# A change to a kernel

A Trainium2 kernel in raw Bass. Each change is traced through the code before it is run; then its result is given, and at the end why.

## The inputs

From the reference program:

~~~python
D_MODEL = 2048
BATCH = 1
SEQ = 256
DEPTH = 1
D_RNN = 2048
RNN_HEADS = 16
RNN_BLOCK = D_RNN // RNN_HEADS
CONV_WIDTH = 4
LRU_C = 8.0
MLA_HEADS = 16
Q_LORA = 512
KV_LORA = 512
QK_NOPE = 128
QK_ROPE = 64
V_HEAD = 128
ROPE_THETA = 10000.0
Q_BLOCK = 128
PEER_HEADS = 8
N_KEYS = 128
N_EXPERTS = N_KEYS * N_KEYS
D_KEY = 256
PEER_TOPK = 16
PEER_CHUNK = 128
DN_ALPHA = (2.0 * DEPTH) ** 0.25
DN_BETA = (8.0 * DEPTH) ** -0.25
LN_EPS = 1e-5
RMS_EPS = 1e-6
IN_WIDTHS = (D_RNN, D_RNN, Q_LORA, KV_LORA, QK_ROPE, D_MODEL, D_MODEL)
IN_COLS = sum(IN_WIDTHS)
IN_SPLITS = tuple(int(v) for v in np.cumsum(IN_WIDTHS)[:-1])
kernel_name = "hybrid_rglru_mla_peer_deepnorm_adaln"
~~~

## The kernel

This version passes the check below. Parts that the changes do not touch are left out, as marked.

~~~python
import math
from contextlib import ExitStack
import numpy as np
import concourse.bass as bass
from concourse import mybir
F32 = mybir.dt.float32
F32R = mybir.dt.float32r
U32 = mybir.dt.uint32
I32 = mybir.dt.int32
ALU = mybir.AluOpType
ACT = mybir.ActivationFunctionType
AX_X = mybir.AxisListType.X
P = 128
D = 2048
S = 256
NT = S // P
KT = D // P
# ... lines 18 to 22 left out
PH, NK, TOPK = 8, 128, 16
# ... lines 24 to 27 left out
GELU_C, GELU_S = 0.044715, 2.0 * math.sqrt(2.0 / math.pi)
# ... lines 29 to 33 left out
UNIT = 2048
RING = 4
B_QC, B_KVC, B_XR, B_G, B_G2, B_RNN, B_MLA, B_O, B_WQ, B_END = 0, 1, 2, 10, 12, 18, 22, 26, 30, 34
# ... lines 37 to 39 left out
GROUP = 4
FRONT, ARENA = 20480, 32520
K_ID, K_MASK, K_ROT, K_IOTA, K_INVF, K_ONES, K_END = 0, 128, 512, 640, 656, 657, 785
# ... lines 43 to 66 left out
def layouts(a):
    w_in, w_ada = a["w_in"][0], a["w_ada"][0]
    first = w_ada[:, :2 * D].reshape(2, RING, 2, P, 2, 4, 512).transpose(5, 0, 1, 3, 2, 4, 6)
# ... lines 70 to 74 left out
    out = {
# ... lines 76 to 81 left out
        "w_uqr": uq[:, :, :, NOPE:].transpose(1, 0, 2, 3).reshape(P, LT * HEADS * ROPE),
        "w_uq_h": uq[:, :, :, :NOPE].transpose(2, 1, 0, 3).reshape(HEADS * P, LT * NOPE),
        "w_uk_h": ukv[:, :, :, :NOPE].transpose(2, 1, 0, 3).reshape(HEADS * P, LT * NOPE),
        "w_uv_p": ukv[:, :, :, NOPE:].reshape(LT, P, HEADS // 2, 2 * VH).transpose(2, 1, 0, 3).reshape(HEADS // 2 * P, LT * 2 * VH),
        "w_rg": gates.transpose(1, 0, 3, 2, 4).reshape(4 * 2 * P, 4 * P),
        "keysT": a["peer_keys"][0].transpose(2, 0, 1).reshape(P, 2 * NK),
# ... lines 88 to 95 stand in the diff
    def __init__(self, eng, sem):
        self.eng, self.sem, self.base, self.n = eng, sem, 0, 0
    def do(self, ins):
        ins.then_inc(self.sem, 1)
        self.n += 1
        return ins
    def wait(self):
        self.eng.wait_ge(self.sem, self.base + self.n)
    def enter(self, i, first, per):
        self.kept, self.per = self.base + self.n, per
        self.base, self.n = i * per + (self.kept - first * per), 0
    def leave(self, rounds):
        assert self.n == self.per, (self.n, self.per)
        self.base, self.n = self.kept + rounds * self.per, 0
def build(nc, t, out):
    with ExitStack() as ctx:
        def sem(name):
            return ctx.enter_context(nc.semaphore(name))
        with nc.sbuf_tensor("front", [P, FRONT], F32) as front, nc.sbuf_tensor("arena", [P, ARENA], F32) as arena:
# ... lines 115 to 118 left out
        ps = ctx.enter_context(nc.psum_tensor("ps", [P, 8, 512], F32))
        R_RING, R_MODS, R_PADA = 0, 8192, 16384
        R_HT, R_WORK, R_HG, R_G, R_OT, R_SM = 0, 4096, 14336, 18432, 26624, 30720
        def at(off, n):
            return arena[:, off:off + n]
        def infront(off, n):
            return front[:, off:off + n]
# ... lines 126 to 128 left out
        def small(n):
            sm[0] += n
            assert sm[0] <= ARENA
            return sm[0] - n
        ring = [infront(R_RING + UNIT * s, UNIT) for s in range(RING)]
        ring3 = [r.rearrange("p (t c) -> p t c", t=4) for r in ring]
        mods = [infront(R_MODS + D * i, D) for i in range(4)]
        pada = [infront(R_PADA + D * i, D) for i in range(2)]
# ... lines 137 to 142 left out
        ident = cst[:, K_ID:K_ID + P]
# ... lines 144 to 160 left out
        o_bn = [small(24) for _ in range(NT)]
        bn6 = [at3(o, 4, 6) for o in o_bn]
        mv2, rstd2 = (at3(small(2 * NT), NT, 2) for _ in range(2))
        shift2 = at(small(NT), NT)
        mv, rstd, shift = ([v[:, T, :] for T in range(NT)] for v in (mv2, rstd2, shift2.unsqueeze(2)))
        zraw = at(small(8), 8)
# ... lines 167 to 173 stand in the diff
        qcT, kvT = at3(W, LT, S), at3(W + 1024, LT, S)
        cosT, sinT, krT = (at(W + o, S) for o in (2048, 2304, 2560))
        qkn = [at(W + 2816 + 2 * S * i, 2 * S) for i in range(2)]
        uqr = at3(R_G, LT, HEADS * ROPE)
        o_qr, o_qrs = R_G + 4096, R_G + 6144
        vv = [at3(R_OT + S * h, NT, VH) for h in range(HEADS)]
# ... lines 180 to 207 left out
        h2 = [at(W + 2 * D + D * i, D) for i in range(NT)]
# ... lines 209 to 215 left out
        tops, topi, topf = tk_at(2 * TOPK), tk_at(2 * TOPK).bitcast(U32), tk_at(2 * TOPK)
# ... lines 217 to 226 left out
            return fresh[:, 3072:4096], (split["hg"][:, 3072:4096] if i < 26 else fresh[:, 0:1024])
        def by_tile(part):
            return part.rearrange("p (k s) -> p k s", k=KT)
# ... lines 230 to 236 stand in the diff
        ln1 = [at(R_HG, D), at(R_HG + D, D)]
        ln2 = [at(R_G + 2 * D, D), at(R_OT, D)]
        ln_t = at(R_OT + D, D)
        norm_rows = arena[0:4, R_G + 2 * D:R_G + 3 * D]
        zeros = colA
# ... lines 242 to 248 stand in the diff
        in_ring = [sem(f"in_ring{i}") for i in range(RING)]
        in_head = [sem(f"in_head{i}") for i in range(2)]
# ... lines 251 to 258 left out
        in_ada = [sem(f"in_ada{i}") for i in range(3)]
        in_ada2 = [sem(f"in_ada2_{i}") for i in range(4)]
# ... lines 261 to 269 stand in the diff
        acc_ok, modc_done, hT_ok = (sem(n) for n in ("acc_ok", "modc_done", "hT_ok"))
        unit_used, out_act, out_dve = (sem(n) for n in ("unit_used", "out_act", "out_dve"))
# ... lines 272 to 278 left out
        mod_done, mod_ok, mix_ok, mix_t, mix_hi = (sem(n) for n in ("mod_done", "mod_ok", "mix_ok", "mix_t", "mix_hi"))
        var_ok, std1_ok, h2T_done, h2T_out = (sem(n) for n in ("var_ok", "std1_ok", "h2T_done", "h2T_out"))
        sc_done, sc_out, stage_ok, best_ok, gexp_ok, topk_ok, zero_ok = (sem(n) for n in (
            "sc_done", "sc_out", "stage_ok", "best_ok", "gexp_ok", "topk_ok", "zero_ok"))
        shift_ok, norm_ok, norm1_ok = sem("shift_ok"), sem("norm_ok"), sem("norm1_ok")
        decay_ok = sem("decay_ok")
# ... lines 285 to 290 stand in the diff
            return ps[:, 2 * (b % 2):2 * (b % 2) + 2, :]
        @block.sync
        def _(sp):
            sp.dma_start(at(o_par, P + 24 + 6 * KT), t["par"]).then_inc(in_par, 16)
            def ada(j, i, first):
                for s in range(RING):
                    if not first:
                        sp.wait_ge(ada_used, i * 8 + (16 * j + 2 * (s - 3)))
                    sp.dma_start(ring[s], t["ada_first"][bass.ds(i * (RING * P) + (8 * j + s) * P, P), :]).then_inc(in_ring[s], 16)
# ... lines 300 to 303 left out
            for j in range(4):
                if j == 0:
                    ada(0, 0, True)
                    sp.dma_start(at(R_HT, KT * S), t["xT"]).then_inc(in_xT, 16)
                with sp.Fori(1 if j == 0 else 0, 2) as i:
                    ada(j, i, False)
                for c, b in enumerate((B_QC, B_KVC, B_XR)):
                    if j >= 2:
                        sp.wait_ge(unit_used, 3 * j - 5 + c)
# ... lines 313 to 318 left out
            def units(w, g, b):
                for s in range(RING):
                    sp.wait_ge(unit_used, b * RING + (s - 3))
                    sp.dma_start(ring[s], t[w][bass.ds(g * (RING * P) + s * P, P), :]).then_inc(in_ring[s], 16)
            sp.dma_start(at(R_G, LT * HEADS * ROPE), t["w_uqr"]).then_inc(in_uqr, 16)
            sp.wait_ge(ada_used, 2 * ADA_UNITS)
            for s in range(RING):
                sp.dma_start(ring[s][:, 0:1024], half_unit(1, s)).then_inc(in_ring[s], 16)
# ... lines 327 to 335 left out
            def unit_load(b, s):
                sp.wait_ge(unit_used, 4 * b + s - 3)
                sp.dma_start(ring[s], input_unit(b, s)).then_inc(in_ring[s], 16)
# ... lines 339 to 368 left out
            sp.dma_start(at3(W, NT, D), t["x"][0].rearrange("(t p) c -> p t c", p=P)).then_inc(in_x2, 16)
# ... lines 370 to 372 left out
            sp.wait_ge(unit_used, 4 * (B_RNN + 4))
            for i, n in enumerate(("ln1_g", "ln1_b")):
                sp.dma_start(ln1[i], bass.AP(t[n].tensor, t[n].offset, [[0, P], [1, D]])).then_inc(in_ln1, 16)
            with sp.Fori(0, 4) as g:
                units("w_o_u", g, g + B_O)
            def query_weights(u, landed):
                sp.dma_start(wslot[u], t["peer_wq_u"][u * P:(u + 1) * P, :]).then_inc(landed, 16)
            sp.wait_ge(slo_ok, 16)
            query_weights(9, in_wq[9])
            for s in range(RING):
                sp.wait_ge(unit_used, 4 * B_WQ + s - 3)
# ... lines 384 to 390 left out
            sp.wait_ge(unit_used, 4 * B_WQ + 5)
            query_weights(15, in_wq[15])
            for s in range(RING):
                sp.wait_ge(unit_used, 4 * B_WQ + s + 6)
# ... lines 395 to 402 left out
            sp.wait_ge(in_out, 64 * NT)
        @block.gpsimd
        def _(pool):
# ... lines 406 to 420 left out
            for e in range(TOPK):
                s = first_u[e]
                if e == 0:
                    pool.wait_ge(topk_ok, 1)
                elif s == 2 and e < 4:
                    pool.wait_ge(dots_done, 2 * GROUP)
                elif s in first_u[:e]:
# ... lines 428 to 504 stand in the diff
                return pe.matmul(o, l, r, start=start, stop=stop, skip_group_check=True, **k)
            pe.wait_ge(in_cst, 16)
            def unit(b, s):
                o = psblock(b).rearrange("p b (h c) -> p (b h) c", h=2)
                pe.wait_ge(in_ring[s], 16 * (b + SLOT_BASE))
                w = ring[s][:, 0:1024].rearrange("p (t c) -> p t c", t=4)
# ... lines 511 to 514 left out
                last.then_inc(unit_used, 1)
# ... lines 516 to 529 left out
            def early_unit(j, c):
# ... lines 531 to 537 left out
                last.then_inc(unit_used, 1)
# ... lines 539 to 553 left out
            mm(ps[:, 4, 0:S], cst[:, K_ROT:K_ROT + P], krraw, True, True).then_inc(krot_done, 1)
# ... lines 555 to 641 left out
            def head_unit(b, s):
# ... lines 643 to 649 left out
                for k in range(4):
# ... lines 651 to 656 left out
                    for T in range(NT if b >= B_G else 0):
                        rows, ot = slice(T * P, (T + 1) * P), psblock(b)[:, T, :]
# ... lines 659 to 689 left out
            def split_blocks(b0, src, evac, ready, first=0, rounds=2, between=None, behind=None):
                hi, lo = by_tile(src[0]), by_tile(src[1])
                with pe.Fori(first, rounds) as g:
                    for k2 in range(2):
# ... lines 694 to 697 left out
                        for s in range(RING):
# ... lines 699 to 702 left out
                            for k in range(4):
                                kt = 4 * s + k
                                start, end = kt == 0, kt == KT - 1
                                for T in range(NT):
                                    rows = slice(T * P, (T + 1) * P)
# ... lines 708 to 713 left out
            def modulation(ch):
                pe.wait_ge(col_ok, 6 if ch == 3 else 5)
                if ch:
                    pe.wait_ge(mod_ok, ch)
                for kt in range(KT):
                    last = mm(ps[:, 4 + kt // 4, kt % 4 * P:(kt % 4 + 1) * P],
                              arena[:, o_mod + (2 + ch) * KT + kt:o_mod + (2 + ch) * KT + kt + 1].to_broadcast([P, P]), ident, True, True)
                last.then_inc(mod_done, 1)
# ... lines 722 to 725 left out
            def branch_blocks(first, rounds, between=None):
                split_blocks(B_G2, S_HT, lambda g, k: pe.wait_ge(out_act, g * 2 + (B_G2 + k - 1)),
                             first=first, rounds=rounds, between=between, ready=lambda s: pe.wait_ge(slo_ok, s + 1))
            def attended_blocks(first, rounds, behind):
                split_blocks(B_MLA, S_OT, lambda g, k: pe.wait_ge(out_dve, g * 2 + (5 + k)),
                             first=first, rounds=rounds, ready=lambda s: pe.wait_ge(slo_ok, 12), behind=behind)
            def output_blocks(first, rounds, behind=None):
                split_blocks(B_O, S_MIX, lambda g, k: pe.wait_ge(out_dve, g * 2 + (9 + k)),
                             first=first, rounds=rounds, ready=lambda s: pe.wait_ge(slo_ok, 12 + s + 1), behind=behind)
# ... lines 735 to 780 left out
            def query_unit(u, half=(0, 1, 2, 3), depth=(0, 1, 2, 3)):
# ... lines 782 to 787 left out
                else:
                    pe.wait_ge(in_ring[s], 16 * (B_WQ + SLOT_BASE))
# ... lines 790 to 802 left out
            def first_half(m, s):
                if m == 0:
                    pe.wait_ge(in_ring[s], 16 * (B_WQ + SLOT_BASE))
# ... lines 806 to 810 left out
            def first_scores(m):
                pe.wait_ge(*((half_ok, 1) if m == 0 else (out_act, B_RNN + 1)))
                mm(ps[:, 2 + m, 0:P], qT[0][:, m, 0:P], keysT[:, m, :], True, True).then_inc(score0_done, 1)
# ... lines 814 to 842 left out
            query_unit(0, (2, 3)).then_inc(unit_used, 1)
            for s in range(1, RING):
                query_unit(s, (2, 3)).then_inc(unit_used, 1)
            for b in range(1, 4):
                pe.wait_ge(*((stage_ok, 2) if b == 1 else (out_act, B_RNN + b)))
                for s in range(RING):
                    query_unit(RING * b + s).then_inc(unit_used, 1)
                    if s == 0:
# ... lines 851 to 872 stand in the diff
                for j in range(4):
                    last = mm(ps[:, j, :], ident[0:4, n:n + 1].to_broadcast([4, P]), norm_rows[:, j * 512:(j + 1) * 512], True, True)
                last.then_inc(rows_ok, 1)
            pe.wait_ge(zero_ok, 1)
            for T in range(NT):
                pe.wait_ge(*((out_act, B_RNN + 5) if T == 0 else (mod_ok, 4)))
# ... lines 879 to 885 stand in the diff
                    for n in range(4):
                        products(PH + n, T)
                        row_broadcast(n)
                with pe.Fori(1 if T == 0 else PH + 4, (T + 1) * PH - 1) as H:
                    products(H, T)
                if T == 0:
                    products(PH - 1, T, end=True)
# ... lines 893 to 900 stand in the diff
            A = act.activation
            act.dma_start(cst, t["cst"]).then_inc(in_cst, 16)
            pos = t["positions"]
            act.dma_start(pt[0].bitcast(I32), bass.AP(pos.tensor, pos.offset, [[0, P], [1, S]])).then_inc(in_pos, 16)
            act.wait_ge(in_par, 16)
            A(sigc, colB[:, 0:16], ACT.Sigmoid).then_inc(sigc_ok, 1)
            act.wait_ge(y_need, 1)
            A(lt[1], lt[0], ACT.Exp, scale=-1.0).then_inc(y_ok, 1)
            act.wait_ge(r_ok, 1)
            A(pt[3], pt[2], ACT.Sin).then_inc(sin_ok, 1)
            A(pt[4], pt[2], ACT.Sin, scale=0.5).then_inc(sin_ok, 1)
            def latent(b, off, bank):
                act.wait_ge(unit_used, 10 + b)
                A(at(off, 1024), ps[:, bank:bank + 2, :].rearrange("p b c -> p (b c)"), ACT.Copy).then_inc(out_act, 1)
# ... lines 915 to 917 left out
            A(krraw, ps[:, 4, 0:S], ACT.Copy).then_inc(kr_out, 1)
            def channels_out(b, off, func=ACT.Copy):
                act.wait_ge(unit_used, 4 * (b + 1))
# ... lines 921 to 924 left out
            for i in range(2):
                act.wait_ge(ssq_done, i + 1)
                A(rs2[i], ps[:, 6 + i, 0:S], ACT.Sqrt, bias=eps_rms, scale=1.0 / RANK).then_inc(std_ok, 1)
            act.wait_ge(hT_ok, KT)
            A(S_HT[0], at(S_HT[2], KT * S), ACT.Copy).then_inc(shi_ok, 1)
            for g in range(4):
                act.wait_ge(q_done, g + 1)
                A(at(o_qr + 512 * g, 512), ps[:, 4 + g, :], ACT.Copy).then_inc(q_out, 1)
            def head_weight(i):
# ... lines 934 to 937 left out
                else:
                    act.wait_ge(unit_used, 4 * b + s - 1 if i > 1 else 4 * B_XR + 5)
# ... lines 940 to 945 left out
                A(wh[1], ring[s][:, 1024:2048], ACT.Copy).then_inc(whi_ok, 1)
            head_weight(0)
            head_weight(1)
            act.wait_ge(unit_used, 4 * (B_XR + 2))
            A(infront(GR + 512, 512), ps[:, 3, :], ACT.Copy).then_inc(out_act, 1)
            def output(h):
                act.wait_ge(h_o, h + 1)
                A(at(R_OT + S * h, S), ps[:, 7, S:2 * S], ACT.Copy).then_inc(h_oout, 1)
            def probabilities(h):
# ... lines 955 to 957 left out
                A(at(W + 4736, 3 * P), ps[:, 6, 0:3 * P], ACT.Copy).then_inc(h_tout, 1)
            def gate_out(g, k):
# ... lines 960 to 963 left out
                act.sem_inc(gates_out, 1)
            def recurrence(g):
# ... lines 966 to 975 left out
                A(at(GT, 1024), at(GT, 1024), ACT.Sigmoid, scale=GELU_S).then_inc(gelu_ok, 1)
                act.wait_ge(tanh_ok, g + 1)
                A(infront(TP, 1024), infront(TP, 1024), ACT.Sqrt).then_inc(sqrt_ok, 1)
                if g == 3:
                    act.wait_ge(unit_used, 4 * B_SPLIT + 26)
# ... lines 981 to 983 left out
            for h in range(HEADS):
# ... lines 985 to 991 left out
                A(qkn[h % 2], ps[:, 4, :], ACT.Copy).then_inc(h_qkout, 1)
                act.wait_ge(h_v, h + 1)
                A(at3(R_OT + S * (h - h % 2), 2, S)[:, :, h % 2 * VH:(h % 2 + 1) * VH], ps[:, 7, 0:2 * VH].rearrange("p (a c) -> p a c", a=2), ACT.Copy).then_inc(h_vout, 1)
# ... lines 995 to 1005 left out
                A(sc[:, P:3 * P], sc[:, P:3 * P], ACT.Exp, bias=snm[:, 1:2], scale=SM_SCALE, accum_out=ssum[:, 1:2]).then_inc(h_exp, 1)
# ... lines 1007 to 1015 left out
            def high(src):
                A(src[0], at(src[2], KT * S), ACT.Copy).then_inc(shi_ok, 1)
            def weight(g, b, s):
                act.wait_ge(in_ring[s], g * 32 + 16 * (b + SLOT_BASE))
                act.wait_ge(unit_used, g * 8 + (4 * b + s - 1))
                A(whi[s % 2], ring[s], ACT.Copy).then_inc(whi_ok, 1)
# ... lines 1022 to 1036 left out
            def branch_gate(g, b):
                k = b % 2
                act.wait_ge(unit_used, g * 8 + 4 * (b + 1))
                if b == B_G2:
                    act.wait_ge(mod_used, 4 * KT)
                A(arena[:, bass.ds(g * 2048 + (R_G + 2048 + 1024 * k), 1024)],
                  ps[:, 2 * k:2 * k + 2, :].rearrange("p b c -> p (b c)"), ACT.Sigmoid).then_inc(out_act, 1)
            act.wait_ge(wlo_ok, 4 * (B_G2 - B_SPLIT) + 2)
# ... lines 1045 to 1051 stand in the diff
            modulation(1)
            def mixed_high(j):
                act.wait_ge(mix_t, j + 1)
                A(split["w1"][:, 1024 * j:1024 * (j + 1)], ps[:, 4 + 2 * (j % 2):6 + 2 * (j % 2), :].rearrange("p b c -> p (b c)"), ACT.Copy).then_inc(mix_hi, 1)
# ... lines 1056 to 1074 left out
            def norm(T, c, n):
                act.wait_ge(shift_ok, n)
                x = x1[T][:, 512 * c:512 * (c + 1)]
                A(x, x, ACT.Identity, bias=shift[T], scale=rstd[T][:, 1:2]).then_inc(norm_ok, 1)
# ... lines 1079 to 1090 left out
            def stage_scores(H, ahead):
                A(stage, arena[:, bass.ds(H * (2 * NK) + (R_OT + ahead * 2 * NK), 2 * NK)], ACT.Copy).then_inc(stage_ok, 1)
            def gate_exp(H, ahead):
                act.wait_ge(best_ok, H + (ahead + 1))
                A(gexp, best, ACT.Exp, bias=negbest, accum_out=gsum).then_inc(gexp_ok, 1)
            def query(b):
                k = b % 2
                act.wait_ge(unit_used, 4 * (B_WQ + b + 1))
                if b >= 2:
                    act.wait_ge(sc_done, b - 1)
                A(at(R_G + KT * S + 1024 * k, 1024), ps[:, 2 * k:2 * k + 2, :].rearrange("p b c -> p (b c)"), ACT.Copy).then_inc(out_act, 1)
            def scores_out(b):
# ... lines 1103 to 1110 stand in the diff
                for i in range(GROUP):
                    last = A(arena[:, bass.ds(H * TOPK + (o_gate + n * GROUP + i), 1)], zs[:, c0 + i:c0 + i + 1], ACT.Copy, scale=zg[:, c0 + i:c0 + i + 1])
                last.then_inc(a_ok, 1)
            def diagonals(H, q):
                act.wait_ge(a_ok, H * (TOPK // GROUP) + (q + 3))
# ... lines 1116 to 1122 stand in the diff
                return A(qT[0][:, m, 0:P], ps[:, m, 0:P], ACT.Copy)
            def first_stage(m):
                act.wait_ge(score0_done, m + 1)
                A(stage[:, m * NK:(m + 1) * NK], ps[:, 2 + m, 0:NK], ACT.Copy).then_inc(stage_ok, 1)
# ... lines 1127 to 1137 left out
            A(qT[0][:, 0:2, P:2 * P], ps[:, 0, :].rearrange("p (m s) -> p m s", m=2)[:, :, P:2 * P], ACT.Copy).then_inc(half_ok, 1)
            gate_exp(0, 0)
            act.sem_inc(a_ok, 2)
            act.wait_ge(unit_used, 4 * (B_WQ + 1))
            A(at(R_G + KT * S + 512, 512), ps[:, 1, :], ACT.Copy).then_inc(out_act, 1)
            scores_out(0)
# ... lines 1144 to 1182 stand in the diff
                A(rstd[T][:, 0:1], mv[T][:, 1:2], ACT.Sqrt, bias=eps_ln).then_inc(std1_ok, 1)
            last = NT * PH - 1
# ... lines 1185 to 1218 stand in the diff
            me = Chain(dve, dve_s)
            V = dve
            TT, TS, STT = V.tensor_tensor, V.tensor_scalar, V.scalar_tensor_tensor
            me.do(V.memset(eps_rms, RMS_EPS))
            me.do(V.memset(eps_ln, LN_EPS))
# ... lines 1224 to 1229 left out
            def softplus():
# ... lines 1231 to 1234 left out
                dve.sem_inc(y_need, 1)
# ... lines 1236 to 1256 left out
            def angles():
# ... lines 1258 to 1267 left out
                c1 = 6.28125
# ... lines 1269 to 1277 left out
                dve.sem_inc(r_ok, 1)
# ... lines 1279 to 1515 left out
            def last_rows(g, i):
                dve.wait_ge(in_ada2[i % 4], g * 32 + (3 * 64 + 16 * (i // 4 + 1)))
                dve.wait_ge(mod_used, g * 8 + (7 * KT + i))
                STT(last_part, ada_raw2[i % 4], cact[:, bass.ds(g * 8 + i, 1)], last_part, ALU.mult, ALU.add).then_inc(mod_used, 1)
# ... lines 1520 to 1569 left out
            def joined_affine(g, i):
                if i == 1:
                    mixed_low(3)
                if i == 2:
                    dve.wait_ge(in_ln1, 32)
                    dve.wait_ge(mod_ok, 3)
# ... lines 1576 to 1599 left out
            def last_stats(T):
# ... lines 1601 to 1605 left out
                V.bn_aggr(mv[T], bn6[T][:, :, :]).then_inc(var_ok, 1)
            def last_scale(T):
# ... lines 1608 to 1610 left out
                TS(shift[T], mv[T][:, 0:1], rstd[T][:, 1:2], -1.0, ALU.mult, ALU.mult).then_inc(shift_ok, 1)
            dve.wait_ge(unit_used, 4 * B_WQ)
# ... lines 1613 to 1615 left out
            dve.sem_inc(out_dve, 1)
# ... lines 1617 to 1621 left out
            for c in range(2):
                dve.wait_ge(h2T_done, c + 1)
                for a in range(4):
                    kt = 4 * c + a
                    last = TS(hT[:, kt, 0:P], ps[:, 4 + c, a * P:(a + 1) * P], g_col[:, kt:kt + 1], b_col[:, kt:kt + 1], ALU.mult, ALU.add)
                last.then_inc(h2T_out, 1)
            for c in range(4):
                xs = x1[1][:, 512 * c:512 * (c + 1)]
# ... lines 1630 to 1636 stand in the diff
            pairs = [(cand.rearrange("p a b -> p (a b)"), best, bestj)]
            def hold():
                me.wait()
                dve.sem_inc(dve_gate, 1)
# ... lines 1641 to 1655 left out
            def top_halves(H):
                if isinstance(H, int) and H == 0:
                    for a in range(2):
                        dve.wait_ge(stage_ok, a + 1)
                        dve.sem_inc(dve_gate, 1)
                        top16(halves[a:a + 1])
                else:
# ... lines 1663 to 1673 stand in the diff
            def experts(H):
                me.wait()
                me.do(TS(ranki[:, 0:TOPK], bestj, 4, None, ALU.logical_shift_right))
                me.do(TS(ranki[:, TOPK:], bestj, 15, None, ALU.bitwise_and))
                me.wait()
                me.do(V.tensor_copy(rankf, ranki))
# ... lines 1680 to 1688 left out
                STT(arena[:, bass.ds(H * TOPK + o_idx, TOPK)].bitcast(U32), keyf[:, 0:TOPK], float(NK), keyf[:, TOPK:], ALU.mult, ALU.add
                    ).then_inc(topk_ok, 1)
# ... lines 1691 to 1703 left out
            dve.wait_ge(h2T1_out, 6)
            V.memset(zeros, 0.0).then_inc(zero_ok, 1)
# ... lines 1706 to 1716 stand in the diff
                TT(u, u, z, ALU.mult).then_inc(z_ok, 1)
            for e in range(TOPK):
                s, q = first_u[e], e // GROUP
                if e % GROUP == 0:
                    dve.wait_ge(a_ok, q + 1)
                dve.wait_ge(in_u[s], 16 * (first_u[:e + 1].count(s)))
                V.tensor_tensor_reduce(uslot[s], uslot[s], h2[0], 1.0, 0.0, ALU.mult, ALU.add, zraw[:, e % 8:e % 8 + 1]).then_inc(dots_done, 1)
                if e % GROUP == GROUP - 1:
# ... lines 1725 to 1741 stand in the diff
                    cs = slice(512 * c, 512 * (c + 1))
                    me.do(STT(x1[T][:, cs], x1[T][:, cs], mv[T][:, 0:1], ln2[0][:, cs], ALU.subtract, ALU.mult))
                    if c == 0:
                        dve.wait_ge(std1_ok, T + 3)
                        me.do(V.reciprocal(rstd[T][:, 1:2], rstd[T][:, 0:1]))
                    me.wait()
                    STT(x1[T][:, cs], x1[T][:, cs], rstd[T][:, 1:2], ln2[1][:, cs], ALU.mult, ALU.add).then_inc(ln2_ok, 1)
            def residual_of(T, cs):
                me.wait()
                me.do(STT(x1[T][:, cs], x1[T][:, cs], ALPHA, h2[T][:, cs], ALU.mult, ALU.add))
                me.wait()
                me.do(V.bn_stats(bn6[T][:, cs.start // 512, :], x1[T][:, cs]))
            def chunk(c):
# ... lines 1755 to 1761 stand in the diff
                    gated_sum(0, c)
                me.wait()
                dve.sem_inc(rows_need, 1)
            def norm_row(n, op):
                dve.wait_ge(rows_ok, n + 1)
                for T in range(NT):
                    me.do(TT(x1[T], x1[T], ps[:, 0:4, :].rearrange("p b c -> p (b c)"), op))
                me.wait()
                dve.sem_inc(rows_need, 1)
            def first_stats():
                for c in range(4):
                    residual_of(0, chunk(c))
                me.wait()
                V.bn_aggr(mv[0], bn6[0][:, :, :]).then_inc(var_ok, 1)
            def first_rows():
                dve.wait_ge(ln2_rows_ok, 2)
                normalized(0)
# ... lines 1779 to 1798 stand in the diff
            me.wait()
            V.bn_aggr(mv[1], bn6[1][:, :, :]).then_inc(var_ok, 1)
            normalized(1)
INPUTS = ("x", "c", "positions", "w_ada", "b_ada", "w_in", "conv_w", "conv_b", "w_rg_a", "b_rg_a", "w_rg_x", "b_rg_x",
          "rg_lambda", "w_rnn_out", "q_norm_g", "w_uq", "kv_norm_g", "w_ukv", "w_mla_out", "w_o", "ln1_g", "ln1_b",
# ... lines 1804 to 1815 left out
~~~

## The check

Each version is built for the chip and then run in the instruction-level simulator with its race detector on. The run must end, and the outputs must be finite and agree with the reference within bounds. A version can fail by a data race, a semaphore race, a deadlock, NaN or inf, wrong values, a read of memory that it has not written, or a refusal by the build. The simulator fills memory that was never written with NaN and refuses most reads of bytes that still belong to an earlier tile. The race detector takes semaphore waits and drains, with what follows from them, as order. Queue order serves between TensorE's matmuls and transposes, except in the row-tile case below; on another engine it does not order a compute instruction's write after an earlier compute instruction's read, whatever the distance. It also counts as data races, when nothing orders them, two engines on one PSUM bank and 32-partition quadrant, reads included; two matmuls from different row tiles of one tiling mode into one bank and quadrant; and two Pool instructions in which different Q7 cores both read or both write the same 16 partitions, the cores being counted from each operand's start partition. A wait on an engine's compute instruction covers its earlier compute instructions. Most reads of SBUF or PSUM bytes last written under another tensor's name are refused, padding included.

## Change 1, to the kernel above

~~~diff
--- before.py
+++ after.py
@@ -88,8 +88,9 @@
     }
     for n in ("w_rnn_out", "w_mla_out", "w_o", "peer_wq"):
         out[n + "_u"] = unit_rows(a[n][0], wide)
-    for n in ("ln1_g", "ln1_b", "ln2_g", "ln2_b", "peer_u", "peer_v"):
+    for n in ("ln1_g", "ln1_b", "ln2_g", "ln2_b"):
         out[n] = a[n]
+    out["peer_uv"] = np.concatenate([a["peer_u"][0], a["peer_v"][0]], axis=1).reshape(-1, D)
     return {n: np.ascontiguousarray(v) for n, v in out.items()}
 DOTS_STEPS, TOPK_STEPS = 12, 25
 class Chain:
@@ -167,7 +168,7 @@
         zu = at(small(8), 8)
         zg = at(small(8), 8)
         zs = at(small(8), 8)
-        idxu, idxv = (at(small(8), 8).bitcast(U32) for _ in range(2))
+        idx = at(small(16), 16).bitcast(U32)
         o_gate = small(NT * EXPERTS)
         o_idx = small(NT * EXPERTS)
         W = R_WORK
@@ -230,7 +231,7 @@
         whi = [split["pada"][:, UNIT * i:UNIT * (i + 1)] for i in range(2)]
         wlo = [split["ring"][:, UNIT * i:UNIT * (i + 1)] for i in range(RING)]
         reused = [pada[1], mods[0], at(R_G, D), at(R_G + D, D)]
-        wslot = ring + [pada[0]] + reused + [at(R_G + 3 * D, D), mods[3]] + reused + [pada[0]]
+        wslot = ring + [pada[0]] + reused + [at(R_G + 3 * D, D), infront(R_MODS + 3 * D, D)] + reused + [pada[0]]
         wslot3 = [w.rearrange("p (t c) -> p t c", t=4) for w in wslot]
         ln_cols = colA[:, 0:2 * KT]
         g_col, b_col = colA[:, 32:32 + KT], colA[:, 48:48 + KT]
@@ -242,7 +243,10 @@
         zeros4 = zeros.unsqueeze(1).to_broadcast([P, 4, P])
         qT = [at3(R_G + KT * S + 1024 * i, 4, S) for i in range(2)]
         uslot = [at(R_HG, D), at(R_HG + D, D), mods[1], mods[2]] + ring
-        vslot = [at(R_G + 3 * D, D)] + reused + [pada[0], at(R_HT, D), at(R_HT + D, D)]
+        gate2 = at(R_G + 3 * D, D)
+        vslot = [infront(R_MODS + 3 * D, D)] + reused + [pada[0], at(R_HT, D), at(R_HT + D, D)]
+        pair = [at(R_HG, 2 * D), infront(R_RING, 2 * D), infront(R_RING + 2 * D, 2 * D), infront(R_MODS + 2 * D, 2 * D),
+                infront(R_MODS, 2 * D), at(R_G, 2 * D), infront(R_PADA, 2 * D), at(R_HT, 2 * D)]
         first_u = (0, 1, 2, 3, 4, 5, 6, 7, 0, 1, 2, 3, 4, 5, 6, 7)
         diag = [at(W + 8192 + P * i, P) for i in range(8)]
         in_cst, in_par, in_pos, in_xT, in_kr = (sem(n) for n in ("in_cst", "in_par", "in_pos", "in_xT", "in_kr"))
@@ -261,9 +265,10 @@
         mod_used, col_ok = sem("mod_used"), sem("col_ok")
         in_u = [sem(f"in_u{i}") for i in range(8)]
         in_v = [sem(f"in_v{i}") for i in range(8)]
+        in_pair = in_u
         dve_s, act_s, pool_s = sem("dve_self"), sem("act_self"), sem("pool_self")
         rope_ok = sem("rope_ok")
-        pool_gate, dve_gate = sem("pool_gate"), sem("dve_gate")
+        pool_gate, dve_gate, act_gate = sem("pool_gate"), sem("dve_gate"), sem("act_gate")
         ada_used = sem("ada_used")
         sigc_ok, y_need, y_ok = (sem(n) for n in ("sigc_ok", "y_need", "y_ok"))
         r_ok, sin_ok = sem("angles_ok"), sem("sin_ok")
@@ -285,6 +290,10 @@
         whi_ok, wlo_ok, shi_ok, slo_ok = (sem(n) for n in ("whi_ok", "wlo_ok", "shi_ok", "slo_ok"))
         dots_done, z_ok, a_ok, diag_ok, pv_done, y_done = (sem(n) for n in ("dots_done", "z_ok", "a_ok", "diag_ok", "pv_done", "y_done"))
         ln2_ok, in_out = sem("ln2_ok"), sem("in_out")
+        rows = t["peer_uv"]
+        row_pairs = rows.rearrange("(n two) d -> n (two d)", two=2)
+        def pair_landed(H, e):
+            return H * 32 + (16 * (e // 8) + 16)
         ada_v = t["w_ada"][0].rearrange("(t p) c -> p t c", p=P)
         block = ctx.enter_context(nc.Block())
         def psblock(b):
@@ -428,77 +437,53 @@
                     pool.wait_ge(dots_done, 2 * GROUP + first_u.index(s) + 1)
                 elif s >= 4:
                     pool.wait_ge(unit_used, 4 * B_WQ + s - 3)
-                pool.indirect_dma_start(uslot[s], None, t["peer_u"][0], bass.IndirectOffsetOnAxis(arena[:, o_idx + e:o_idx + e + 1].bitcast(U32), 0)
+                pool.indirect_dma_start(uslot[s], None, rows, bass.IndirectOffsetOnAxis(arena[:, o_idx + e:o_idx + e + 1].bitcast(U32), 0)
                                         ).then_inc(in_u[s], 16)
-            def index_group(ix, H, e):
+            def index_at(e):
+                return bass.IndirectOffsetOnAxis(arena[:, o_idx + e:o_idx + e + 1].bitcast(U32), 0)
+            def first_v(e):
+                if e < 8:
+                    pool.wait_ge(unit_used, 4 * B_WQ + (11, 12, 13, 14, 15, 16, 16, 16)[e])
+                else:
+                    pool.wait_ge(pv_done, 2 * GROUP + e - 7)
+                pool.indirect_dma_start(vslot[e % 8], None, rows, index_at(e), element_offset=D).then_inc(in_v[e % 8], 16)
+            def first_pair(s):
+                pool.wait_ge(dots_done, 2 * GROUP + (10, 14, 16, 16, 16, 16, 16, 16)[s])
+                if s >= 3:
+                    pool.wait_ge(pv_done, 2 * GROUP + (9, 11, 13, 14, 16)[s - 3])
+                pool.indirect_dma_start(pair[s], None, row_pairs, index_at(TOPK + s)).then_inc(in_pair[s], 16)
+            def pair_group(H, e):
                 pool.sem_inc(pool_gate, 1)
-                me.do(pool.tensor_copy(ix[:, e % 8:e % 8 + GROUP], arena[:, bass.ds(H * TOPK + (o_idx + e), GROUP)].bitcast(U32)))
+                me.do(pool.tensor_copy(idx[:, e % 16:e % 16 + GROUP], arena[:, bass.ds(H * TOPK + (o_idx + e), GROUP)].bitcast(U32)))
                 me.wait()
                 pool.sem_inc(pool_gate, 1)
-            def u_group(H, ahead, q):
-                e = ahead * TOPK + q * GROUP
-                if q == 0:
-                    pool.wait_ge(topk_ok, H + (ahead + 1))
-                pool.wait_ge(dots_done, H * TOPK + (e + GROUP))
-                index_group(idxu, H, e)
-                for s in range(e % 8, e % 8 + GROUP):
-                    pool.indirect_dma_start(uslot[s], None, t["peer_u"][0], bass.IndirectOffsetOnAxis(idxu[:, s:s + 1], 0)).then_inc(in_u[s], 16)
-            def v_group(H, q):
-                e = q * GROUP
-                pool.wait_ge(pv_done, H * TOPK + (e + GROUP))
-                index_group(idxv, H, e)
-                for s in range(e % 8, e % 8 + GROUP):
-                    pool.indirect_dma_start(vslot[s], None, t["peer_v"][0], bass.IndirectOffsetOnAxis(idxv[:, s:s + 1], 0)).then_inc(in_v[s], 16)
-            def first_v(s):
-                pool.wait_ge(unit_used, 4 * B_WQ + (10, 12, 13, 14, 15, 16, 16, 16)[s])
-                pool.indirect_dma_start(vslot[s], None, t["peer_v"][0], bass.IndirectOffsetOnAxis(arena[:, o_idx + s:o_idx + s + 1].bitcast(U32), 0)
-                                        ).then_inc(in_v[s], 16)
-            u_group(0, 1, 0)
-            first_v(0)
-            u_group(0, 1, 1)
-            u_group(0, 1, 2)
-            for s in (1, 2, 3):
-                first_v(s)
-            u_group(0, 1, 3)
-            for s in (4, 5, 6, 7):
-                first_v(s)
-            for q in (2, 3):
-                v_group(0, q)
+                for i in range(e, e + GROUP):
+                    s = i % 8
+                    pool.wait_ge(pv_done, H * TOPK + (i + 1))
+                    pool.sem_inc(pool_gate, 1)
+                    pool.indirect_dma_start(pair[s], None, row_pairs, bass.IndirectOffsetOnAxis(idx[:, i % 16:i % 16 + 1], 0)).then_inc(in_pair[s], 16)
+            pool.wait_ge(topk_ok, 2)
+            first_pair(0)
+            for e in (0, 1):
+                first_v(e)
+            first_pair(1)
+            for e in (2, 3):
+                first_v(e)
+            first_pair(2)
+            for e in range(4, TOPK):
+                first_v(e)
+            for s in range(3, 8):
+                first_pair(s)
             last = NT * PH - 1
-            with pool.Fori(1, last - 2) as H:
-                me.enter(H, 1, 2 * TOPK // GROUP)
-                for q in range(TOPK // GROUP):
-                    u_group(H, 1, q)
-                    v_group(H, q)
-            me.leave(last - 3)
-            u_group(last - 1, 0, 0)
-            v_group(last - 2, 0)
-            v_group(last - 2, 1)
-            u_group(last - 1, 0, 1)
-            v_group(last - 2, 2)
-            u_group(last - 1, 0, 2)
-            v_group(last - 2, 3)
-            v_group(last - 1, 0)
-            u_group(last - 1, 0, 3)
-            v_group(last - 1, 1)
-            u_group(last, 0, 0)
-            v_group(last - 1, 2)
-            v_group(last - 1, 3)
-            u_group(last, 0, 1)
-            v_group(last, 0)
-            u_group(last, 0, 2)
-            v_group(last, 1)
-            pool.wait_ge(dots_done, last * TOPK + 3 * GROUP + GROUP)
-            def one(table, e, slots, landed):
-                o, s = o_idx + last * TOPK + e, e % 8
-                pool.indirect_dma_start(slots[s], None, t[table][0], bass.IndirectOffsetOnAxis(arena[:, o:o + 1].bitcast(U32), 0)).then_inc(landed[s], 16)
-            for u, v in ((12, 8), (13, None), (14, 9), (15, 10), (None, 11)):
-                if u is not None:
-                    one("peer_u", u, uslot, in_u)
-                if v is not None:
-                    pool.wait_ge(pv_done, last * TOPK + v + 1)
-                    one("peer_v", v, vslot, in_v)
-            v_group(last, 3)
+            with pool.Fori(1, last) as H:
+                me.enter(H, 1, TOPK // GROUP)
+                for e in range(8, 8 + TOPK, GROUP):
+                    if e == TOPK:
+                        pool.wait_ge(topk_ok, H + 2)
+                    pair_group(H, e)
+                me.leave(last - 1)
+            for e in (8, 12):
+                pair_group(last, e)
         @block.tensor
         def _(pe):
             def mm(o, l, r, start, stop, **k):
@@ -851,22 +836,27 @@
                         scores(b - 1)
             scores(3)
             pe.sem_inc(pv_done, 2 * GROUP)
+            def first_products():
+                for e in range(TOPK):
+                    s = e % 8
+                    pe.wait_ge(in_v[s], 16 * (e // 8 + 1))
+                    pe.wait_ge(diag_ok, e + 1)
+                    for j in range(4):
+                        last = mm(ps[:, j, :], diag[s], vslot[s][:, j * 512:(j + 1) * 512], False, False)
+                    last.then_inc(pv_done, 1)
             def products(H, T, count=TOPK, end=False):
                 for e in range(count):
-                    q = e % (2 * GROUP)
-                    pe.wait_ge(in_v[q], H * 32 + 16 * (e // (2 * GROUP) + 1))
+                    s = e % 8
+                    pe.wait_ge(in_pair[s], pair_landed(H, e))
                     pe.wait_ge(diag_ok, H * TOPK + (e + 1))
                     for j in range(4):
-                        last = mm(ps[:, 4 * T + j, :], diag[q], vslot[q][:, j * 512:(j + 1) * 512], False, end and e == TOPK - 1)
+                        last = mm(ps[:, 4 * T + j, :], diag[s], pair[s][:, D + j * 512:D + (j + 1) * 512], False, end and e == TOPK - 1)
                     last.then_inc(pv_done, 1)
-            def last_products(H, T, count):
+            def last_product(H, T):
                 pe.wait_ge(diag_ok, H * TOPK + TOPK)
-                for e in range(TOPK - count, TOPK):
-                    pe.wait_ge(in_v[e % 8], H * 32 + 32)
+                pe.wait_ge(in_pair[7], pair_landed(H, TOPK - 1))
                 for j in range(4):
-                    for e in range(TOPK - count, TOPK):
-                        last = mm(ps[:, 4 * T + j, :], diag[e % 8], vslot[e % 8][:, j * 512:(j + 1) * 512], False, e == TOPK - 1)
-                    last.then_inc(y_done, 1)
+                    mm(ps[:, 4 * T + j, :], diag[7], pair[7][:, D + j * 512:D + (j + 1) * 512], False, True).then_inc(y_done, 1)
             def row_broadcast(n):
                 pe.wait_ge(in_rows, 64)
                 pe.wait_ge(*((ln2_rows_ok, 1) if n == 3 else (rows_need, n + 1)))
@@ -879,7 +869,7 @@
                 for j in range(4):
                     mm(ps[:, 4 * T + j, :], zeros, zeros4, True, False)
                 if T == 0:
-                    products(0, 0)
+                    first_products()
                     pe.wait_ge(sc_out, 12)
                     modulation(3)
                 else:
@@ -893,8 +883,8 @@
                     pe.wait_ge(pv_done, 2 * GROUP + EXPERTS)
                     pe.sem_inc(y_done, 4)
                 else:
-                    products(NT * PH - 1, T, count=TOPK - 2)
-                    last_products(NT * PH - 1, T, 2)
+                    products(NT * PH - 1, T, count=TOPK - 1)
+                    last_product(NT * PH - 1, T)
         @block.scalar
         def _(act):
             me = Chain(act, act_s)
@@ -1045,7 +1035,7 @@
             weights(B_G2, branch_gate, rounds=3)
             def modulation(ch):
                 act.wait_ge(mod_done, ch + 1)
-                A(mods[ch], ps[:, 4:8, :].rearrange("p b c -> p (b c)"), ACT.Copy).then_inc(mod_ok, 1)
+                A(gate2 if ch == 3 else mods[ch], ps[:, 4:8, :].rearrange("p b c -> p (b c)"), ACT.Copy).then_inc(mod_ok, 1)
             high(S_OT)
             modulation(0)
             weights(B_RNN)
@@ -1103,8 +1093,8 @@
                 act.wait_ge(sc_done, b + 1)
                 for T in range(NT):
                     A(at(R_OT + D * T + 512 * b, 512), ps[:, 4 + 2 * (b % 2) + T, :], ACT.Copy).then_inc(sc_out, 1)
-            def weigh(H, ahead, q):
-                n, c0, c1 = ahead * (TOPK // GROUP) + q, q % 2 * GROUP, (q % 2 + 1) * GROUP
+            def weigh(H, q):
+                n, c0, c1 = q, q % 2 * GROUP, (q % 2 + 1) * GROUP
                 act.wait_ge(z_ok, H * (TOPK // GROUP) + (n + 1))
                 me.do(A(zs[:, c0:c1], zu[:, c0:c1], ACT.Sigmoid, scale=GELU_S))
                 me.wait()
@@ -1116,7 +1106,20 @@
                 for i in range(GROUP):
                     e = q * GROUP + i
                     act.wait_ge(pv_done, H * TOPK + (e + 1))
+                    act.sem_inc(act_gate, 1)
                     A(diag[e % 8], ident, ACT.Copy, scale=arena[:, bass.ds(H * TOPK + (o_gate + e), 1)]).then_inc(diag_ok, 1)
+            def last_rows(n, e0, e1):
+                H, o = NT * PH - 1, o_gate + (NT * PH - 1) * TOPK
+                act.wait_ge(z_ok, H * (TOPK // GROUP) + 4 + n)
+                me.do(A(zs[:, e0 % 8:e1 % 8 + 1], zu[:, e0 % 8:e1 % 8 + 1], ACT.Sigmoid, scale=GELU_S))
+                me.wait()
+                for e in range(e0, e1 + 1):
+                    last = A(at(o + e, 1), zs[:, e % 8:e % 8 + 1], ACT.Copy, scale=zg[:, e % 8:e % 8 + 1])
+                last.then_inc(a_ok, 1)
+                act.wait_ge(a_ok, H * (TOPK // GROUP) + 6 + n)
+                for e in range(e0, e1 + 1):
+                    act.wait_ge(pv_done, H * TOPK + (e + 1))
+                    A(diag[e % 8], ident, ACT.Copy, scale=at(o + e, 1)).then_inc(diag_ok, 1)
             act.sem_inc(sc_out, 4)
             def half_out(m):
                 act.wait_ge(half_done, m + 1)
@@ -1144,39 +1147,37 @@
             act.wait_ge(sc_out, 6)
             act.wait_ge(topk_ok, 1)
             stage_scores(0, 1)
-            weigh(0, 0, 0)
-            weigh(0, 0, 1)
+            weigh(0, 0)
+            weigh(0, 1)
             gate_exp(0, 1)
             query(1)
             scores_out(1)
             act.wait_ge(sc_out, 8)
             act.wait_ge(topk_ok, 2)
             stage_scores(0, 2)
-            weigh(0, 0, 2)
-            weigh(0, 0, 3)
+            weigh(0, 2)
+            weigh(0, 3)
             query(2)
             scores_out(2)
-            weigh(0, 1, 0)
-            gate_exp(0, 2)
             query(3)
             scores_out(3)
             act.wait_ge(sc_out, 12)
-            diagonals(0, 0)
-            for q in range(1, TOPK // GROUP):
-                weigh(0, 1, q)
+            for q in range(TOPK // GROUP):
                 diagonals(0, q)
-            modulation(3)
+            def head(H, staged=True, first=0):
+                for q in range(first, TOPK // GROUP):
+                    weigh(H, q)
+                    diagonals(H, q)
+                    if q == 0:
+                        gate_exp(H, 1)
+                    if q == 1 and staged:
+                        act.wait_ge(topk_ok, H + 2)
+                        act.sem_inc(act_gate, 1)
+                        stage_scores(H, 2)
             def loop(first, end):
                 with act.Fori(first, end) as H:
                     me.enter(H, first, TOPK // GROUP)
-                    for q in range(TOPK // GROUP):
-                        if q == 0:
-                            act.wait_ge(topk_ok, H + 2)
-                            stage_scores(H, 2)
-                        if q == 1:
-                            gate_exp(H, 2)
-                        weigh(H, 1, q)
-                        diagonals(H, q)
+                    head(H)
                 me.leave(end - first)
             def ln2_std(T):
                 act.wait_ge(var_ok, T + 3)
@@ -1185,34 +1186,27 @@
             def ln2_row(n, dst):
                 act.wait_ge(rows_ok, n + 1)
                 A(dst, ps[:, 0:4, :].rearrange("p b c -> p (b c)"), ACT.Copy).then_inc(ln2_rows_ok, 1)
-            loop(1, PH + 4)
+            weigh(1, 0)
+            diagonals(1, 0)
+            modulation(3)
+            gate_exp(1, 1)
+            weigh(1, 1)
+            diagonals(1, 1)
+            act.wait_ge(topk_ok, 3)
+            stage_scores(1, 2)
+            head(1, first=2)
+            loop(2, PH + 4)
             ln2_row(2, ln2[1])
-            loop(PH + 4, last - 2)
+            loop(PH + 4, last - 1)
             ln2_row(3, ln2[0])
             ln2_std(0)
-            act.wait_ge(topk_ok, last)
-            stage_scores(last, 0)
-            diagonals(last - 2, 0)
-            diagonals(last - 2, 1)
-            weigh(last - 1, 0, 0)
-            gate_exp(last, 0)
-            weigh(last - 1, 0, 1)
-            diagonals(last - 2, 2)
-            weigh(last - 1, 0, 2)
-            diagonals(last - 2, 3)
-            diagonals(last - 1, 0)
-            weigh(last - 1, 0, 3)
-            diagonals(last - 1, 1)
-            weigh(last, 0, 0)
-            diagonals(last - 1, 2)
-            diagonals(last - 1, 3)
-            weigh(last, 0, 1)
-            diagonals(last, 0)
-            diagonals(last, 1)
-            weigh(last, 0, 2)
-            diagonals(last, 2)
-            weigh(last, 0, 3)
-            diagonals(last, 3)
+            head(last - 1, staged=False)
+            for q in range(3):
+                weigh(last, q)
+                diagonals(last, q)
+            last_rows(0, 12, 13)
+            last_rows(1, 14, 14)
+            last_rows(2, 15, 15)
             ln2_std(1)
         @block.vector
         def _(dve):
@@ -1630,7 +1624,7 @@
                 TS(xs, xs, rstd[1][:, 1:2], shift[1], ALU.mult, ALU.add).then_inc(norm1_ok, 1)
             def topk(H):
                 top_halves(H)
-                top_pairs()
+                top_pairs(H)
                 experts(H)
                 expert_gates(H)
             halves = [(stage[:, a * NK:(a + 1) * NK], tops[:, a * TOPK:(a + 1) * TOPK], topi[:, a * TOPK:(a + 1) * TOPK]) for a in range(2)]
@@ -1663,11 +1657,14 @@
                     dve.wait_ge(stage_ok, H + 2)
                     dve.sem_inc(dve_gate, 1)
                     top16(halves)
-            def top_pairs():
+            def top_pairs(H):
                 me.do(TT(cand, tops[:, 0:TOPK].unsqueeze(2).to_broadcast([P, TOPK, TOPK]),
                          tops[:, TOPK:].unsqueeze(1).to_broadcast([P, TOPK, TOPK]), ALU.add))
                 me.wait()
-                me.do(V.tensor_copy(topf, topi))
+                if isinstance(H, int) and H == 0:
+                    me.do(TS(topf, topi, 2.0, None, ALU.mult))
+                else:
+                    me.do(V.tensor_copy(topf, topi))
                 hold()
                 top16(pairs)
                 TS(negbest, best[:, 0:1], -1.0, None, ALU.mult).then_inc(best_ok, 1)
@@ -1706,11 +1703,13 @@
             me.wait()
             dve.sem_inc(dots_done, 2 * GROUP)
             def gelu_of(H, q):
-                c0, c1 = q % 2 * GROUP, (q % 2 + 1) * GROUP
-                dve.wait_ge(dots_done, H * TOPK + (q * GROUP + 3 * GROUP))
+                gelu_rows(H, q * GROUP, q * GROUP + GROUP)
+            def gelu_rows(H, e0, e1):
+                c0, c1 = e0 % 8, e0 % 8 + e1 - e0
+                dve.wait_ge(dots_done, H * TOPK + (2 * GROUP + e1))
                 z, u = zraw[:, c0:c1], zu[:, c0:c1]
                 me.do(TT(u, z, z, ALU.mult))
-                me.do(TT(zg[:, c0:c1], z, arena[:, bass.ds(H * TOPK + (o_gate + q * GROUP), GROUP)], ALU.mult))
+                me.do(TT(zg[:, c0:c1], z, arena[:, bass.ds(H * TOPK + (o_gate + e0), e1 - e0)], ALU.mult))
                 me.wait()
                 me.do(TS(u, u, GELU_C, 1.0, ALU.mult, ALU.add))
                 me.wait()
@@ -1725,17 +1724,30 @@
                     gelu_of(0, q)
                 if e == 2 * GROUP - 1:
                     topk(1)
-            def dots(H, T, topk_too):
+            def dot(H, T, e):
+                s = e % 8
+                dve.wait_ge(in_pair[s], pair_landed(H, e))
+                u = pair[s][:, 0:D]
+                V.tensor_tensor_reduce(u, u, h2[T], 1.0, 0.0, ALU.mult, ALU.add, zraw[:, s:s + 1]).then_inc(dots_done, 1)
+            def dots(H, T):
                 for q in range(TOPK // GROUP):
-                    b = q % 2
-                    c0, c1 = b * GROUP, (b + 1) * GROUP
                     dve.wait_ge(a_ok, H * (TOPK // GROUP) + (q + 1))
-                    for s in range(c0, c1):
-                        dve.wait_ge(in_u[s], H * 32 + 16 * (q // 2 + 1))
-                        V.tensor_tensor_reduce(uslot[s], uslot[s], h2[T], 1.0, 0.0, ALU.mult, ALU.add, zraw[:, s:s + 1]).then_inc(dots_done, 1)
+                    for e in range(q * GROUP, (q + 1) * GROUP):
+                        dot(H, T, e)
                     gelu_of(H, q)
-                    if q == 0 and topk_too:
+                    if q == 0:
                         topk(H + 1)
+            def last_dots(H, T):
+                for q in range(3):
+                    dve.wait_ge(a_ok, H * (TOPK // GROUP) + (q + 1))
+                    for e in range(q * GROUP, (q + 1) * GROUP):
+                        dot(H, T, e)
+                    gelu_of(H, q)
+                dve.wait_ge(a_ok, H * (TOPK // GROUP) + 4)
+                for e0, e1 in ((12, 14), (14, 15), (15, 16)):
+                    for e in range(e0, e1):
+                        dot(H, T, e)
+                    gelu_rows(H, e0, e1)
             def normalized(T):
                 dve.wait_ge(var_ok, T + 3)
                 for c in range(4):
@@ -1755,7 +1767,7 @@
                 return slice(512 * c, 512 * (c + 1))
             def gated_sum(T, c):
                 dve.wait_ge(y_done, 4 * T + c + 1)
-                me.do(TT(h2[T][:, chunk(c)], ps[:, 4 * T + c, :], mods[3][:, chunk(c)], ALU.mult))
+                me.do(TT(h2[T][:, chunk(c)], ps[:, 4 * T + c, :], gate2[:, chunk(c)], ALU.mult))
             def sums_read():
                 dve.wait_ge(mod_ok, 4)
                 for c in range(4):
@@ -1779,20 +1791,19 @@
             def loop(first, end, T):
                 with dve.Fori(first, end) as H:
                     me.enter(H, first, DOTS_STEPS + TOPK_STEPS)
-                    dots(H, T, True)
+                    dots(H, T)
                 me.leave(end - first)
             loop(1, PH, 0)
-            dots(PH, 1, True)
-            dots(PH + 1, 1, True)
+            dots(PH, 1)
             sums_read()
-            dots(PH + 2, 1, True)
+            dots(PH + 1, 1)
             norm_row(0, ALU.mult)
-            dots(PH + 3, 1, True)
+            dots(PH + 2, 1)
             norm_row(1, ALU.add)
             first_stats()
-            loop(PH + 4, NT * PH - 1, 1)
+            loop(PH + 3, NT * PH - 1, 1)
             first_rows()
-            dots(NT * PH - 1, 1, False)
+            last_dots(NT * PH - 1, 1)
             for c in range(4):
                 gated_sum(1, c)
                 residual_of(1, chunk(c))
~~~

### Trace

1. Hunks in order.
- Layouts: `peer_u` and `peer_v` merge into `peer_uv`, shape [2·N_EXPERTS, D].
- `idxu`, `idxv` become one `idx` of 16 columns.
- `wslot`: `mods[3]` becomes `infront(R_MODS + 3 * D, D)`, the same bytes.
- New `gate2` at `R_G + 3 * D`; `vslot[0]` moves to front `mods[3]`; eight `pair` slots of 2·D.
- `in_pair = in_u`; new semaphore `act_gate`; `rows`, `row_pairs`, `pair_landed`.
- Pool: first u gathers read `rows`; `first_v`, `first_pair`, `pair_group` replace the u and v groups; new loop `Fori(1, last)` with `me.enter` and `me.leave`.
- PE: `first_products`, `products` from `pair`, `last_product`.
- ACT: `modulation(3)` writes `gate2` and moves later; `weigh` loses `ahead`; `last_rows`, `head`, new order.
- DVE: `top_pairs(H)` doubles `topf` for head 0; `gelu_rows`, `dot`, `last_dots`; `gated_sum` reads `gate2`; the unrolled heads shift.

2. Indices. Row 2n of `rows` is u of expert n, and row 2n+1 is its v. Head 0 has `topf` doubled, so the index is 2·(128·i1 + i2) = 2n. The u gather reads row 2n, and `first_v` with `element_offset=D` reads row 2n+1. Heads 1 to 15 keep n and read `row_pairs[n]`. The Trainium skill does not say what `element_offset` does; read as named, it is consistent.

3. Pool `Chain` in the loop. Does the count after the loop match the increments? The lines:
`with pool.Fori(1, last) as H:` / `me.enter(H, 1, TOPK // GROUP)` / four `pair_group` calls / `me.leave(last - 1)`.
`me.leave` is now indented inside the `with`, where the removed code had it outside. `leave` asserts `n == per` and sets `base`; it emits no instruction. The body is traced once, with four `me.do` calls, so 4 == 4 holds. `last` = 15, trips are H = 1..14, so rounds = 14 = `last - 1`. The base becomes kept + 56, an integer, and `pair_group(15, 8)` waits for kept + 57. The indentation changes nothing.

4. `in_pair` counts. Head 0 puts two u gathers on each `in_u[s]`, giving 32. `first_pair(s)` brings 48, and `pair_landed(1, e<8)` = 32 + 16 = 48. Loop trip H, i = 8..15 loads head H's second half: 32H + 32, matching `pair_landed(H, e>=8)`. i = 16..23 loads head H+1's first half: 32(H+1) + 16. The tail ends at 512 = `pair_landed(15, 15)`. The values agree on every trip.

5. Slot reuse in the loop. `pv_done` starts at 8, so product e of head H leaves it at 16H + e + 9. `pair_group` waits `pv_done >= H*16 + i + 1`, which is the product of expert i − 8, the last user of slot i % 8. That product follows its diagonal, `weigh`, `z_ok` and the dot, so the u half is free too. For H = 1, i = 8 the wait is 25, head 1 product 0. For H = 14, i = 23 it is 248, head 14 product 15.

6. `idx` reuse. The copy for e = 8 writes `idx[:, 8:12]`, last read by four gathers of the previous trip. No `pv_done` wait precedes the copy within its group. The group before it waited for `pv_done >= (H-1)*16 + 24`, head H−1 product 15, which followed `in_pair` for experts 8..15. Those gathers had completed. For e = 16 the columns 0:4 were read for head H's experts 0..3, and the waits up to 16H + 16 (product 7) cover them. The index source for e = 16 is guarded by `topk_ok >= H + 2`.

7. First pairs against aliased bytes.
- `pair[0]` = `uslot[0:2]`, last dotted at e = 8, 9: `dots_done` 8 + 10.
- `pair[1]` = `ring[0:2]` = `uslot[4:6]`, e = 12, 13: 8 + 14. `pair[2]` needs e = 15: 8 + 16.
- `pair[3]` = `mods[2]`, `mods[3]` = `uslot[3]`, `vslot[0]`: product 8 gives `pv_done` 17 = 8 + 9.
- `pair[4]` = `mods[0]`, `mods[1]`; `vslot[2]` product 10 gives 19 = 8 + 11.
- `pair[5]` = `vslot[3:5]`, product 12: 21. `pair[6]` = `vslot[5]`, `vslot[1]`, product 13: 22. `pair[7]` = `vslot[6:8]`, product 15: 24.
All match. `first_v(0)` overwrites `wslot[10]`; unit u leaves `unit_used` at 4·B_WQ + u + 1, so 11 is right. `pada[1]` is `wslot[11]` (12), and so on to `pada[0]` = `wslot[15]` (16).

8. Deadlock at head 0 to 1. ACT now runs `query(3)`, `scores_out(3)` and all of `diagonals(0, q)` before `weigh(1, 0)`. PE needs `in_v` from Pool, which first passes `topk_ok >= 2` and `dots_done` 18, 22, 24. DVE's head 0 dots need `a_ok` up to 4 (2 + `weigh(0,0)`, `weigh(0,1)`), and `topk(1)` needs `stage_scores(0, 1)` and `gate_exp(0, 1)`, all before those diagonals. `gate_exp(0, 2)` is removed and returns as `gate_exp(1, 1)`, waiting `best_ok >= 3` from `topk(2)`, which follows `gelu_of(1, 0)`. `stage_scores(0, 2)` was issued earlier. No cycle forms.

9. `gate2`. ACT writes `R_G + 3D`, which is `wslot[9]`, after `mod_done >= 4`. PE increments that after all query units, so the reads are over. The `qT` region is `R_G + 4096` to `+6144`, below it. PE zeroes banks 4..7 for T = 1 after `mod_ok >= 4`, and DVE reads `gate2` after `mod_ok >= 4` in `sums_read`.

10. Steady state. In `head(H)`: `diagonals(H, q)` waits `a_ok >= 4H + q + 3`, the value `weigh(H, q)` produces. It waits `pv_done` for expert e − 8 before rewriting `diag[e % 8]`. DVE waits `a_ok >= 4H + q + 1`, two groups back, before reusing `zraw`, `zu`, `zg`. `stage_scores(H, 2)` waits `topk_ok >= H + 2`, after `topk(H+1)` read `stage`. Stagings run up to head 15 at H = 13, and `head(14, staged=False)` still runs `gate_exp` for head 15. The DVE loop steps stay 12 + 25, since `dots` keeps three `me.do` per group.

11. Tile change. `sums_read` now follows `dots(8)` and waits `y_done` from head 7, which needs only head 7 diagonals. PE runs `products(8)`, then `row_broadcast(0)` on `rows_need >= 1`; DVE has finished `dots(8)` and passes. `dots(9)` q ≥ 2 needs `products(9)` 0..7, after that broadcast. `norm_row(0)` follows `dots(9)` and releases `row_broadcast(1)`, which stands before `products(10)`. `norm_row(1)` follows `dots(10)` and releases `row_broadcast(2)` before `products(11)`. With the old order `dots(PH+1)` before `sums_read` would have blocked; the shift removes that. `row_broadcast(3)` waits `ln2_rows_ok >= 1`, which ACT gives only after `loop(2, 12)`, heads up to 11. PE has done `products(11)` by then, and `ln2_row(2)` comes before `head(12)`, so PE proceeds.

12. Last head. `z_ok` reaches 63 after three groups, then 64, 65, 66; `last_rows(n)` waits 64 + n. `a_ok` is 65 after `weigh(15, 2)`, then 66 + n, matching the wait. DVE waits `a_ok >= 64` (`weigh(15, 1)`, columns 4:8) before rewriting them. Columns 4:6, 6:7, 7:8 are disjoint and agree on both engines. `last_product` waits `diag_ok >= 256` and `in_pair[7] >= 512`. `ln2[0]` at `R_G + 2D` and `ln2[1]` at `R_OT` lie outside every pair slot.

13. Unseen lines. The last line of `INPUTS` and the binding of `t["peer_uv"]` are left out, as are `expert_gates` and the front of the Pool block.

14. Weighing. No printed line leaves an access unordered, and every count agrees. The riskiest new access is the `first_pair` gather into `pair[3]`, over `uslot[3]` and `vslot[0]`, closed by the `dots_done >= 24` and `pv_done >= 17` waits. The forecast is a pass.

Verdict before the run: it passes the check (chance of passing: 66 in 100).

### Result

The version passed the check. It also gave the right result on a Trainium2 chip.

## Why change 1 passed

A near version failed with a data race:

~~~text
RaceCondition: Single-core race (core 0)
WRITE(arena) without proper synchronization with prior op READ(arena) that updates in_u0 to 64, but this WRITE only waited on in_u0 >= 48.
Prior Instruction I-1148 :  PL DMACopy out=[dt.float32@arena_set+14336:[[32520, 128], [1, 4096]]] in=[dt.float32@in_peer_uv_set:[[4096, 16384], [1, 4096]], dt.uint32@arena_set+31909:[[32520, 128], [1, 1]], R[Pool_last_index_1146]] queue=qPoolDynamic mode=Copy oob_is_err=True cce_op=AluOpType.bypass single_packet=False ant_dge_precooked=False  update:S[in_u0]+=16
[cut]
~~~

From that version to this one:

~~~diff
--- before.py
+++ after.py
@@ -169,5 +169,5 @@
         zg = at(small(8), 8)
         zs = at(small(8), 8)
-        idx8 = at(small(8), 8).bitcast(U32)
+        idx = at(small(16), 16).bitcast(U32)
         o_gate = small(NT * EXPERTS)
         o_idx = small(NT * EXPERTS)
@@ -455,5 +455,5 @@
             def pair_group(H, e):
                 pool.sem_inc(pool_gate, 1)
-                me.do(pool.tensor_copy(idx8[:, e % 8:e % 8 + GROUP], arena[:, bass.ds(H * TOPK + (o_idx + e), GROUP)].bitcast(U32)))
+                me.do(pool.tensor_copy(idx[:, e % 16:e % 16 + GROUP], arena[:, bass.ds(H * TOPK + (o_idx + e), GROUP)].bitcast(U32)))
                 me.wait()
                 pool.sem_inc(pool_gate, 1)
@@ -462,5 +462,5 @@
                     pool.wait_ge(pv_done, H * TOPK + (i + 1))
                     pool.sem_inc(pool_gate, 1)
-                    pool.indirect_dma_start(pair[s], None, row_pairs, bass.IndirectOffsetOnAxis(idx8[:, s:s + 1], 0)).then_inc(in_pair[s], 16)
+                    pool.indirect_dma_start(pair[s], None, row_pairs, bass.IndirectOffsetOnAxis(idx[:, i % 16:i % 16 + 1], 0)).then_inc(in_pair[s], 16)
             pool.wait_ge(topk_ok, 2)
             first_pair(0)
~~~

The most fragile place is the index staging buffer `idx`, read by each gather of `pair_group` and rewritten by `pool.tensor_copy` there. The copy precedes its group's `pv_done` waits, so only waits that stand before the copy protect it.

In the near version the buffer had 8 columns, indexed `e % 8`. At H = 1, e = 16 the copy writes columns 0:4, last read by the e = 8 gathers that bring `in_u0` to 64. Pool had waited for `pv_done >= 32`, head 1 product 7, which needed `in_pair` only at 48. The message has these numbers: the read "updates in_u0 to 64, but this WRITE only waited on in_u0 >= 48". The cut message does not print the writer, but only the loop's gather for i = 8 at H = 1 brings `in_u0` to 64; it reads `idx8` column 0, and this copy is the only printed write to that column.

With 16 columns and `e % 16`, the e = 16 copy writes 0:4 while the e = 8 gathers read 8:12. Each column range is rewritten four groups later, after waits on products that themselves waited for those gathers.

The rule is in the check and the message: Pool's queue order does not order a compute instruction's write after an earlier compute instruction's or gather's read. The Trainium skill, DMA: Bandwidth & Descriptors, likewise gives the completion semaphore as a DMA's ordering. The near version on a chip: not run.

The trace in hindsight. Step 6 decided it: it followed `idx` reuse for e = 8 and e = 16 to the `pv_done` waits of the preceding group, the place where the near version raced. It did not run e = 12 and e = 20. They close the same way: waits up to 16H + 12 (head H product 3) and 16H + 20 (product 11).

The result settles the doubts of steps 2 and 13: `element_offset=D` selects the v row, and `peer_uv` is bound. Step 7's mapping of unit u to 4·B_WQ + u + 1 and step 9's order of `mod_done` rested partly on left-out PE lines. Step 14 named `pair[3]` as riskiest; the near run points to `idx`.

To carry over. When an index buffer for indirect gathers is rewritten in a loop, find for each rewrite the gathers that last read those columns. Check that a wait standing before the copy reaches their full completion count, directly or through a consumer that waited for it.
